# Mixer value projection moved to the seven-product block form, with its operand sums kept in ys and the pool and attention steps reordered

A Trainium2 kernel in Tile, reviewed for correctness before it was run.

## The reference

~~~python
import jax, jax.numpy as jnp
from jax import lax
import numpy as np
D_MODEL = 2048
BATCH = 1
SEQ = 256
DEPTH = 1
CHUNK = 64
MEM_LEN = 256
D_MIX = D_MODEL
D_POOL = D_MIX // 2
POOL_WINDOWS = (2, 4, 8, 16)
N_POOL_GROUPS = len(POOL_WINDOWS)
POOL_GROUP = D_POOL // N_POOL_GROUPS
D_GLA = D_MIX - D_POOL
GLA_HEADS = 4
GLA_DV = D_GLA // GLA_HEADS
GLA_DK = GLA_DV // 2
D_GLA_K = GLA_HEADS * GLA_DK
GLA_GATE_RANK = 16
GLA_GATE_TEMP = 16.0
XATTN_HEADS = 4
XATTN_HEAD_DIM = D_MODEL // XATTN_HEADS
D_FF = ((8 * D_MODEL // 3 + 255) // 256) * 256
RMS_EPS = 1e-6
IN_SPLITS = (D_POOL,
             D_POOL + D_GLA_K,
             D_POOL + 2 * D_GLA_K,
             D_POOL + 2 * D_GLA_K + D_GLA,
             D_POOL + 2 * D_GLA_K + 2 * D_GLA)
IN_COLS = D_POOL + 2 * D_GLA_K + 2 * D_GLA + GLA_GATE_RANK
kernel_name = "hymba_pool_gla_macaron_memxattn"
def rms_norm(x, gain):
    xf = x.astype(jnp.float32)
    y = xf * lax.rsqrt(jnp.mean(xf * xf, axis=-1, keepdims=True) + RMS_EPS)
    return (y * gain.astype(jnp.float32)).astype(x.dtype)
def swiglu(h, w_gate, w_up, w_down):
    return (jax.nn.silu(h @ w_gate) * (h @ w_up)) @ w_down
def pool_mixer(u, pool_w, pool_scale):
    b, s, _ = u.shape
    uf = u.astype(jnp.float32).reshape(b, s, N_POOL_GROUPS, POOL_GROUP)
    cs = jnp.cumsum(uf, axis=1)
    count = jnp.arange(1, s + 1, dtype=jnp.float32)
    diffs = []
    for g, w in enumerate(POOL_WINDOWS):
        cs_g = cs[:, :, g]
        lagged = jnp.pad(cs_g, ((0, 0), (w, 0), (0, 0)))[:, :s]
        mean = (cs_g - lagged) / jnp.minimum(count, float(w))[None, :, None]
        diffs.append(mean - uf[:, :, g])
    d = jnp.stack(diffs, axis=2).astype(u.dtype)
    y = jnp.einsum('bsgc,gcd->bsgd', d, pool_w)
    return y.reshape(b, s, D_POOL) * pool_scale
def gla_mixer(q, k, v, g, a_lr, w_a2, b_a, head_norm):
    b, s, _ = q.shape
    nc = s // CHUNK
    dt = v.dtype
    log_a = jax.nn.log_sigmoid((a_lr @ w_a2 + b_a).astype(jnp.float32)) / GLA_GATE_TEMP
    def chunks(t, d):
        return t.astype(jnp.float32).reshape(b, nc, CHUNK, GLA_HEADS, d)
    qc = chunks(q, GLA_DK) * (GLA_DK ** -0.5)
    kc = chunks(k, GLA_DK)
    vc = chunks(v, GLA_DV)
    cum = jnp.cumsum(chunks(log_a, GLA_DK), axis=2)
    b_end = cum[:, :, -1:]
    k_dec = kc * jnp.exp(b_end - cum)
    q_dec = qc * jnp.exp(b_end)
    scores = jnp.einsum('bnihk,bnjhk->bnhij', qc, k_dec)
    o_intra = jnp.einsum('bnhij,bnjhv->bnihv', scores, vc)
    def step(state, xs):
        q_c, k_c, v_c, decay_c = xs
        o = jnp.einsum('bihk,bhkv->bihv', q_c, state)
        state = decay_c[..., None] * state + jnp.einsum('bjhk,bjhv->bhkv', k_c, v_c)
        return state, o
    xs = (jnp.moveaxis(q_dec, 1, 0), jnp.moveaxis(k_dec, 1, 0),
          jnp.moveaxis(vc, 1, 0), jnp.moveaxis(jnp.exp(b_end[:, :, 0]), 1, 0))
    s0 = jnp.zeros((b, GLA_HEADS, GLA_DK, GLA_DV), jnp.float32)
    _, o_inter = lax.scan(step, s0, xs)
    o = o_intra + jnp.moveaxis(o_inter, 0, 1)
    o = o * lax.rsqrt(jnp.mean(o * o, axis=-1, keepdims=True) + RMS_EPS)
    o = o.reshape(b, s, D_GLA) * head_norm.astype(jnp.float32)
    return o.astype(dt) * jax.nn.silu(g)
def mem_cross_attention(h, mem_h, w_q, w_kv, w_o):
    b, s, _ = h.shape
    q = (h @ w_q).reshape(b, s, XATTN_HEADS, XATTN_HEAD_DIM)
    kv = (mem_h @ w_kv).reshape(b, mem_h.shape[1], 2, XATTN_HEADS, XATTN_HEAD_DIM)
    k, v = kv[:, :, 0], kv[:, :, 1]
    logits = jnp.einsum('bshd,bmhd->bhsm', q, k).astype(jnp.float32) * (XATTN_HEAD_DIM ** -0.5)
    p = jax.nn.softmax(logits, axis=-1).astype(v.dtype)
    o = jnp.einsum('bhsm,bmhd->bshd', p, v).reshape(b, s, D_MODEL)
    return o @ w_o
def setup_inputs(seed: int = 0) -> dict:
    key = jax.random.key(seed)
    ks = jax.random.split(key, 32)
    def dense(k, shape, fan_in):
        return jax.random.normal(k, shape, jnp.float32) * (fan_in ** -0.5)
    def gain(k, shape):
        return 1.0 + 0.02 * jax.random.normal(k, shape, jnp.float32)
    L = DEPTH
    return {
        "x": jax.random.normal(ks[0], (BATCH, SEQ, D_MODEL), jnp.float32),
        "mem": jax.random.normal(ks[1], (BATCH, MEM_LEN, D_MODEL), jnp.float32),
        "ffn1_norm": gain(ks[2], (L, D_MODEL)),
        "ffn1_w_gate": dense(ks[3], (L, D_MODEL, D_FF), D_MODEL),
        "ffn1_w_up": dense(ks[4], (L, D_MODEL, D_FF), D_MODEL),
        "ffn1_w_down": dense(ks[5], (L, D_FF, D_MODEL), D_FF),
        "mix_norm": gain(ks[6], (L, D_MODEL)),
        "w_in": dense(ks[7], (L, D_MODEL, IN_COLS), D_MODEL),
        "pool_w": dense(ks[8], (L, N_POOL_GROUPS, POOL_GROUP, POOL_GROUP), POOL_GROUP),
        "pool_scale": 1.0 + 0.1 * jax.random.normal(ks[9], (L, D_POOL), jnp.float32),
        "gla_w_a2": dense(ks[10], (L, GLA_GATE_RANK, D_GLA_K), GLA_GATE_RANK),
        "gla_b_a": 0.1 * jax.random.normal(ks[11], (L, D_GLA_K), jnp.float32),
        "gla_head_norm": gain(ks[12], (L, D_GLA)),
        "w_out": dense(ks[13], (L, D_MIX, D_MODEL), D_MIX),
        "xattn_norm": gain(ks[14], (L, D_MODEL)),
        "mem_norm": gain(ks[15], (L, D_MODEL)),
        "xattn_w_q": dense(ks[16], (L, D_MODEL, D_MODEL), D_MODEL),
        "xattn_w_kv": dense(ks[17], (L, D_MODEL, 2 * D_MODEL), D_MODEL),
        "xattn_w_o": dense(ks[18], (L, D_MODEL, D_MODEL), D_MODEL),
        "ffn2_norm": gain(ks[19], (L, D_MODEL)),
        "ffn2_w_gate": dense(ks[20], (L, D_MODEL, D_FF), D_MODEL),
        "ffn2_w_up": dense(ks[21], (L, D_MODEL, D_FF), D_MODEL),
        "ffn2_w_down": dense(ks[22], (L, D_FF, D_MODEL), D_FF),
        "final_norm": gain(ks[23], (D_MODEL,)),
    }
def reference(x, mem, ffn1_norm, ffn1_w_gate, ffn1_w_up, ffn1_w_down, mix_norm, w_in,
              pool_w, pool_scale, gla_w_a2, gla_b_a, gla_head_norm, w_out,
              xattn_norm, mem_norm, xattn_w_q, xattn_w_kv, xattn_w_o,
              ffn2_norm, ffn2_w_gate, ffn2_w_up, ffn2_w_down, final_norm):
    for l in range(DEPTH):
        x = x + 0.5 * swiglu(rms_norm(x, ffn1_norm[l]), ffn1_w_gate[l], ffn1_w_up[l], ffn1_w_down[l])
        h = rms_norm(x, mix_norm[l])
        proj = h @ w_in[l]
        u, q, k, v, g, a_lr = jnp.split(proj, list(IN_SPLITS), axis=-1)
        y_pool = pool_mixer(u, pool_w[l], pool_scale[l])
        y_gla = gla_mixer(q, k, v, g, a_lr, gla_w_a2[l], gla_b_a[l], gla_head_norm[l])
        x = x + jnp.concatenate([y_pool, y_gla], axis=-1) @ w_out[l]
        x = x + mem_cross_attention(rms_norm(x, xattn_norm[l]), rms_norm(mem, mem_norm[l]),
                                    xattn_w_q[l], xattn_w_kv[l], xattn_w_o[l])
        x = x + 0.5 * swiglu(rms_norm(x, ffn2_norm[l]), ffn2_w_gate[l], ffn2_w_up[l], ffn2_w_down[l])
    return rms_norm(x, final_norm)
_drawn_inputs = setup_inputs
def setup_inputs(seed=0):
    import zlib
    import numpy as np
    out = dict(_drawn_inputs(seed))
    spreads = {}
    factors = {'ffn1_norm': 5.649,
     'mix_norm': 3.272,
     'gla_b_a': 3.692,
     'gla_head_norm': 8.0,
     'xattn_norm': 8.0,
     'mem_norm': 8.0,
     'ffn2_norm': 21.445,
     'final_norm': 8.263}
    for name, (base, spread) in spreads.items():
        noise = np.random.default_rng([zlib.crc32(name.encode()), seed]).standard_normal(out[name].shape)
        drawn = base * np.exp(spread * noise) if base else spread * noise
        out[name] = __import__('jax').numpy.asarray(drawn.astype(out[name].dtype))
    for name, factor in factors.items():
        out[name] = (out[name] * factor).astype(out[name].dtype)
    return out
~~~

## The kernel before

This version passed the check below.

Parts that the change does not touch are left out, as marked.

~~~python
from contextlib import ExitStack
import concourse.bass as bass
import concourse.tile as tile
from concourse import mybir
from concourse.masks import make_identity
F32 = mybir.dt.float32
F32R = mybir.dt.float32r
AF = mybir.ActivationFunctionType
ALU = mybir.AluOpType
AX = mybir.AxisListType
PSUM = bass.MemoryType.PSUM
P = 128
D = 2048
S = 256
M = 256
FF = 5632
KT = D // P
NB = 512
CH = 64
H = 4
DK = 128
DV = 256
EPS = 1e-6
XHD = D // H
WINDOWS = (2, 4, 8, 16)
PAD = 16
G_FFN1, G_MIX, G_X, G_MEM, G_FFN2, G_PS, G_HN, G_BA, G_END = 0, 16, 32, 48, 64, 80, 88, 96, 100
class Stream:
    AHEAD = 2
    RAW = 3
    FIRST = 4
    def __init__(self):
        self.items = []
        self.units = []
        self.pending = []
        self.behind = set()
    def _flush(self):
        due = [f for n, f in self.pending if n <= 0]
        self.pending = [(n, f) for n, f in self.pending if n > 0]
        self.items += [(None, f) for f in due]
    def op(self, f, after=0):
        self.pending.append((after, f))
        self._flush()
    def unit(self, load, f, split=None):
        self.items.append((len(self.units), f))
        self.units.append((load, split))
        self.pending = [(n - 1, h) for n, h in self.pending]
        self._flush()
    def clump_behind(self, at):
        return at + 1 < len(self.items) and getattr(self.items[at + 1][1], "clump", False)
    def emit(self, load, split):
# ... lines 52 to 76 left out
def build(ctx, tc, I, out):
    nc = tc.nc
    st = Stream()
    head = ctx.enter_context(tc.tile_pool(name="head", bufs=1))
    main = ctx.enter_context(tc.tile_pool(name="main", bufs=1))
    wpool = ctx.enter_context(tc.tile_pool(name="wpool", bufs=1))
    const = ctx.enter_context(tc.tile_pool(name="const", bufs=1))
    tmp = ctx.enter_context(tc.tile_pool(name="tmp", bufs=1))
    psum = ctx.enter_context(tc.tile_pool(name="psum", bufs=4, space=PSUM))
    scope = {"stack": None}
    def open_scope(name, shared=None):
        def f():
            scope["shared"] = shared or {}
            scope["stack"] = ExitStack()
            scope["pool"] = scope["stack"].enter_context(
                tc.tile_pool(name=name, bufs=1, reuse_waits="tile")
            )
        return f
    def shared_tile(tag, n, dt, name, bufs):
# ... lines 96 to 101 left out
        return scope["pool"].tile([P, size], dt, tag=tag, name=name, bufs=bufs)[:, :n]
# ... lines 103 to 105 left out
    def ptile(name):
        return psum.tile([P, 2, NB], F32, tag="ps", name=name)
# ... lines 108 to 113 left out
    def ctile():
        return scope["pool"].tile([P, 2, S], F32, tag="c", name=uid("c"), bufs=2)
    def ttile():
        return shared_tile("t", 2 * S, F32, uid("t"), 3).rearrange("p (a b) -> p a b", a=2)
    LINE = 32
    def whole_lines(pool, shape, dt, tag, name, bufs=1):
# ... lines 120 to 122 left out
        t = pool.tile([shape[0], -(-n // LINE) * LINE], dt, tag=tag, name=name, bufs=bufs)[:, :n]
# ... lines 124 to 130 left out
    ident = head.tile([P, P], F32, tag="ident", name="ident")
    make_identity(nc, ident)
    ones = const.tile([P, P], F32, tag="ones", name="ones")
# ... lines 134 to 143 left out
    dram = ctx.enter_context(tc.tile_pool(name="dram", bufs=1, space=bass.MemoryType.DRAM))
    X = [dram.tile([S, 2 * NB], F32, tag=f"X{b}", name=f"X{b}") for b in range(2)]
    xs = main.tile([P, KT, 2, S], F32R, tag="xs", name="xs")
    ys = main.tile([P, KT, 2, S], F32R, tag="ys", name="ys")
# ... lines 148 to 172 left out
    def diagonal(col):
        d = scope["pool"].tile([P, P], F32, tag="diag", name=uid("diag"), bufs=4)
        nc.vector.tensor_scalar_mul(d, ident, col)
        return d
    def spread(ps, t, d):
        nc.tensor.matmul(ps[:, t * P : (t + 1) * P], ones, d, start=True, stop=True)
    def split_scaled(dst, kt, src, scale):
        hi = nc.scalar.activation(dst[:, kt, 0, :], src, AF.Copy, scale=scale)
        return hi, low_scaled(dst, kt, src, scale)
    def low_scaled(dst, kt, src, scale):
        return nc.vector.scalar_tensor_tensor(
            out=dst[:, kt, 1, :], in0=src, scalar=scale, in1=f32(dst[:, kt, 0, :]),
# ... lines 185 to 201 left out
    def behind_weights(f):
        with tc.issue_after(latest["vector"].ins), tc.issue_after(latest["scalar"].ins):
            return f()
    def among_weights(f):
        scalar, vector = behind_weights(f)
        latest["vector"] = vector
# ... lines 208 to 219 left out
    def row_squares(src, c):
        for h in range(2):
            j = tmp.tile([P, S], mybir.dt.bfloat16, tag="q", name=uid("q"))
            nc.scalar.activation(j, src[h], AF.Square, accum_out=ss[:, h, c : c + 1])
    diag, rows = {}, {}
    def finish_norm(n, spread_too=True):
        nc.vector.tensor_reduce(out=sums, in_=ss[:, :, :n], axis=AX.X, op=ALU.add)
        done = rsqrt(Rcol, sums, D, 2)
        if spread_too:
            diag["R"] = [diagonal(Rcol[:, t : t + 1]) for t in range(2)]
        return done
    def spread_norm():
# ... lines 232 to 234 left out
        R = rows["R"] = scope["pool"].tile([P, S], F32, tag="R", name=uid("R"))
        nc.vector.tensor_copy(R, ps[:, 0, :S])
    def joined(ps, dst, scale=None, first=False):
        c = ctile()
        nc.scalar.copy(c, ps[:, :, S:])
        add = nc.vector.tensor_tensor(out=dst, in0=ps[:, :, :S], in1=c, op=ALU.add)
        if first:
            latest["vector"] = add
        if scale is not None:
            nc.vector.tensor_tensor(out=dst, in0=dst, in1=bc(scale), op=ALU.mult)
    def block_a(srcs, act, evict, delays=(0, 1)):
        n_k = 4 * len(srcs)
        held = {}
        def unit(gi):
            def fn(wh, wl):
                if gi == 0:
                    held["ps"] = [ptile(uid("pa")) for _ in range(2)]
                wh, wl = (w.rearrange("p (k n) -> p k n", n=NB) for w in (wh, wl))
                for kk in range(4):
                    k = 4 * gi + kk
                    last = k == n_k - 1
                    a = act[:, k]
                    for n in range(4):
                        ps = held["ps"][n // 2][:, n % 2, :]
# ... lines 259 to 263 left out
                        for i, (o, w, x) in enumerate(parts):
                            nc.tensor.matmul(
                                o, w, x, start=k == 0 and i == 0, stop=last and i == 1
                            )
            return fn
        for gi, src in enumerate(srcs):
            st.unit(src, unit(gi))
        for p in range(2):
            st.op(lambda p=p: evict(p, held["ps"][p]), delays[p])
    def products(ps, act, k, h, wh, wl, first, last):
        tok = slice(h * P, (h + 1) * P)
        parts = [(act[:, k, 0, tok], wh), (act[:, k, 0, tok], wl), (act[:, k, 1, tok], wh)]
        for i, (a, w) in enumerate(parts):
            nc.tensor.matmul(ps, a, w, start=first and i == 0, stop=last and i == 2)
    def block_t(srcs, act, evict, delays=(0, 0), amid=None):
        n_k = 2 * len(srcs)
        held = {}
        def unit(gi):
            def fn(wh, wl):
                if gi == 0:
                    held["ps"] = [ptile(uid("pt")) for _ in range(2)]
                wh, wl = (w.rearrange("p (k j n) -> p k j n", j=2, n=NB) for w in (wh, wl))
                quarters = [(j, kk) for j in range(2) for kk in range(2)]
                if amid is not None and gi == 0:
                    quarters.sort(key=lambda q: q[1])
                for n, (j, kk) in enumerate(quarters):
                    if amid is not None and n == (1 if gi else 3):
                        amid(gi)
                    k = 2 * gi + kk
                    for h in range(2):
                        products(held["ps"][j][:, h, :], act, k, h, wh[:, kk, j], wl[:, kk, j],
                                 k == 0, k == n_k - 1)
            return fn
        for gi, src in enumerate(srcs):
            st.unit(src, unit(gi))
        for j in range(2):
            st.op(lambda j=j: evict(j, held["ps"][j]), delays[j])
    def jtile():
        return tmp.tile([P, NB], F32, tag="j", name=uid("j"))
    class Sums:
        def __init__(self, name, act, pairs, over, room):
            self.name, self.act, self.pairs, self.over = name, act, pairs, over
            self.room, self.where = room, {}
        def make(self, g):
            act, i = self.act, self.pairs.index(g)
            n = 3 if self.over else 4
            if i == 0 or i >= self.room:
                room, tag = (self.room, self.name) if i == 0 else (1, f"{self.name}{i}")
                t = scope["pool"].tile([P, room * 6 * P], F32R, tag=tag, name=uid(tag))
                held = min(len(self.pairs), self.room) if i == 0 else 1
                t = t[:, : held * 2 * n * P].rearrange("p (g a n s) -> p g a n s", a=2, n=n, s=P)
                self.where.update({i + k: t[:, k] for k in range(held)})
            own = self.where[i]
            a, k = jtile(), slice(2 * g, 2 * g + 2)
            nc.vector.tensor_tensor(
                out=a.rearrange("p (k s) -> p k s", k=2), in0=f32(act[:, k, 0, :]),
                in1=f32(act[:, k, 1, :]), op=ALU.add,
            )
            a = a.rearrange("p (n s) -> p n s", n=4)
            p11, p21, p12, p22 = (a[:, m] for m in range(4))
            nc.vector.tensor_tensor(out=p11, in0=p11, in1=p21, op=ALU.subtract)
            nc.vector.tensor_tensor(out=p21, in0=p22, in1=p21, op=ALU.subtract)
            nc.vector.scalar_tensor_tensor(
                out=p22, in0=p11, scalar=-1.0, in1=p22, op0=ALU.mult, op1=ALU.subtract
            )
            added = nc.vector.tensor_tensor(out=p12, in0=p12, in1=p22, op=ALU.add)
            split(own[:, 0], own[:, 1], a[:, 4 - n :])
            if self.over:
                split(act[:, 2 * g, 0, P:], act[:, 2 * g, 1, P:], p11)
            return None, added
        def parts(self, g):
            i, n = self.pairs.index(g), 3 if self.over else 4
            t = [[self.where[i][:, p, m] for p in range(2)] for m in range(n)]
            return [[self.act[:, 2 * g, p, P:] for p in range(2)]] + t if self.over else t
    SHARE = 768
    def low_parts(lo, src, hi, shared):
# ... lines 340 to 343 left out
        if shared:
            rest = nc.gpsimd.tensor_tensor(
                out=lo[:, n:], in0=src[:, n:], in1=f32(hi[:, n:]), op=ALU.subtract
            )
            tc.add_manual_dep(
# ... lines 349 to 352 left out
    def clump(f):
        f.clump = True
        return f
    def split_seven(u, raw, shared):
# ... lines 357 to 359 left out
        th, tl = (
            wpool.tile([P, 4 * NB], F32R, tag=n, name=f"{n}{u}", bufs=st.AHEAD + 1)
            for n in ("wh", "wl")
        )
        rh, rl = (shared_tile(n, 3 * NB, F32R, f"{n}{u}", 2) for n in ("xh", "xl"))
        for o, a, b in (
            (v[:, 0:2], w[:, 1:3], w[:, 0:1].to_broadcast([P, 2, NB])),
# ... lines 367 to 374 left out
        return [[x.rearrange("p (b n) -> p b n", n=NB) for x in (th, tl, rh, rl)]], None
    def seven(banks, act, sums, g, fresh, ends, weights, order):
        th, tl, rh, rl = weights
        k0, k1, lo, hi = 2 * g, 2 * g + 1, slice(0, P), slice(P, S)
        a11, a12, a22 = ([act[:, k, p, t] for p in range(2)] for k, t in ((k0, lo), (k1, lo), (k1, hi)))
        s3, n1, n4, s2 = sums.parts(g)
        table = {
# ... lines 382 to 386 left out
        for n in order:
            (a, b), wh, wl = table[n]
            for j, (x, w) in enumerate(((a, wh), (a, wl), (b, wh))):
                nc.tensor.matmul(
                    banks[n], x, w, start=n in fresh and j == 0, stop=n in ends and j == 2
                )
    def parts_tile():
        return scope["pool"].tile([P, 4, NB], F32, tag="sg", name=uid("sg"), bufs=2)
    def block_s(srcs, act, sums, order, evict, merge=None, sevens=None, late=0, home=parts_tile,
                more=False):
        sevens = [g for g in order if g in (sevens or sums.pairs)]
# ... lines 398 to 467 left out
        for j in (1, 0):
            f = lambda j=j: join(j)
            st.op(f if merge else clump(f))
    def block_b(srcs, act, evict, delay=0):
        n_k = 4 * len(srcs)
        held = {}
        def unit(gi):
            def fn(wh, wl):
                if gi == 0:
# ... lines 477 to 487 left out
    def wload(dst, w, k0, n, n0, cols=NB):
        nc.sync.dma_start(
            dst, w[k0 * P : (k0 + n) * P, n0 : n0 + cols].rearrange("(k p) n -> p k n", p=P)
        )
    def wblock(w, n0, k0=0, nk=KT):
        def src(k):
            return lambda raw: wload(raw.rearrange("p (k n) -> p k n", n=NB), w, k, 4, n0)
        return [src(k0 + k) for k in range(0, nk, 4)]
    loaded = []
    def wwide(w, n0, k0=0, nk=KT):
        def src(k):
            def load(raw):
# ... lines 500 to 520 left out
    def gain_columns(names, queue):
        t = rows["gain"] = scope["pool"].tile([P, P], F32, tag="gain", name=uid("gain"), bufs=2)
# ... lines 523 to 534 left out
    def x_tile(b):
        xrows[b] = scope["pool"].tile([P, 2, 2 * NB], F32, tag="sg", name=uid("x"), bufs=2)
# ... lines 537 to 586 left out
    def store_x(b):
        for h in range(2):
            nc.sync.dma_start(X[b][h * P : (h + 1) * P, :], xrows[b][:, h])
    def residual(scale, b, last=1):
        def evict(j, ps):
            x = x_cols((2 * b + j) * NB, NB)
            nc.vector.scalar_tensor_tensor(
# ... lines 594 to 597 left out
        return evict
    def early_parts(scale, b):
        def merge(minus, plus):
            for j, e, s in ((1, plus, scale), (0, minus, -scale)):
# ... lines 602 to 614 left out
    def fold(c, gain):
# ... lines 616 to 625 left out
        for h in range(2):
            q = tmp.tile([P, NB], F32, tag="j", name=uid("j"))
            nc.scalar.activation(q, x[:, h], AF.Square, accum_out=ss[:, h, c : c + 1])
    class IntoX:
        def __init__(self, pairs, after, orders, sevens, over=True, room=2, folds=(1, 1, 1, 1)):
            self.sums, self.folds = Sums("ye", ys, pairs, over, room), folds
            self.after, self.orders, self.sevens = after, orders, sevens
        def make_sums(self, after=None):
            for g, n in zip(self.sums.pairs, after or self.after):
                st.op(lambda g=g: among_weights(lambda: self.sums.make(g)), n)
    WHOLE = IntoX((0, 4), (2, 5), ((1, 2, 3, 5, 0, 6, 4, 7), (1, 2, 0, 3, 4, 5, 6, 7)),
                  ((0, 4), (0, 4)))
    OUTPUT = IntoX((0, 4, 6), (0, 4, 9), ((1, 2, 3, 5, 0, 6, 4, 7), (1, 2, 0, 3, 4, 5, 6, 7)),
                   ((0, 4), (0, 4, 6)), room=3, folds=(1, 1, 2, 2))
    REST = IntoX((0,), (2,), ((1, 2, 3, 4, 0, 5), None), ((0,), ()), False)
    END = IntoX((0,), None, None, None)
    def into_x(w, act, scale, gain=None, k0=0, nk=KT, spread_too=True, src=None, way=OUTPUT):
        for b in range(2):
            st.op(lambda b=b: fetch_x(b, src), 2)
# ... lines 645 to 657 left out
    FF_PARTS = ((0, 4), (4, 4), (8, 3))
    PAIRS, ORDER = (0, 2, 4, 6), (0, 1, 2, 3, 4, 6, 5, 7)
    CLEAR = 7
    def ffn(wg, wu, wd, down, amid=None, end=None):
        gate = {}
        x_sums = Sums("xe", xs, PAIRS, True, 4)
        def hidden():
            e = scope["pool"].tile([P, 4, NB], F32, tag="sg", name=uid("sg"), bufs=2)
            return {0: e[:, 2:4], 1: e[:, 0:2]}
        def ev_gate(j, c, fresh):
            if fresh and fresh == 1 + j:
                gate["new"] = hidden()
            g = gate["new"][j] if fresh else c
            gate[j] = g
            for h in range(2):
                nc.scalar.activation(g[:, h, :], c[:, h, :], AF.Silu, scale=Rcol[:, h : h + 1])
        def late_up(held, j, c):
            behind_weights(lambda: ev_up(j, c, held))
        def ev_up(j, c, held=gate):
            g = held[j]
            for h in range(2):
                nc.vector.scalar_tensor_tensor(
                    out=g[:, h, :], in0=c[:, h, :], scalar=Rcol[:, h : h + 1], in1=g[:, h, :],
                    op0=ALU.mult, op1=ALU.mult,
                )
        def turn(g, k, queued=False):
            v = rows_turned(g)
            parts = lambda: split(ys[:, k : k + 4, 0, :], ys[:, k : k + 4, 1, :], v)
            among_weights(parts) if queued else parts()
        for i, g in enumerate(PAIRS):
            st.op(lambda g=g: among_weights(lambda: x_sums.make(g)), (2, 4, 6, 8)[i])
        for lo, n in FF_PARTS:
            whole = n == KT // 4
            for b in range(0, n - 1, 2):
                n0 = (lo + b) * NB
                if lo == b == 0:
                    block_t(wwide(wg, n0), xs, lambda j, ps: ev_gate(j, ps, 1), amid=amid)
                else:
                    block_s(wwide(wg, n0), xs, x_sums, ORDER, lambda j, c: ev_gate(j, c, 0))
                held, up = {}, {}
                into_down = whole and b
                if into_down:
                    st.behind.add(len(st.units) - 1)
                block_s(wwide(wu, n0), xs, x_sums, ORDER, up.__setitem__, late=1)
                st.op(lambda held=held: held.update(gate))
                for j in (1, 0):
# ... lines 704 to 706 left out
                for j in range(2):
                    st.op(lambda j=j, b=b, held=held, queued=not into_down: turn(
                        held[j], 4 * (b + j), queued), wait)
            if lo + n == FF // NB and end is not None:
                end.make_sums((7,))
            if n % 2:
                def both(j, c):
# ... lines 714 to 716 left out
                    else:
                        ev_up(0, c)
                block_s(wtwo(wu, wg, (lo + n - 1) * NB), xs, x_sums, ORDER, both)
                st.op(lambda n=n: turn(gate[0], 4 * (n - 1)), 1)
            down(wd, 4 * lo, 4 * n, lo + n == FF // NB, WHOLE if whole else end or REST)
    st.op(lambda: spare_transposes(12))
    st.op(lambda: turn_gains(0, G_MIX))
    st.op(lambda: x_chunk(0))
    st.op(lambda: spare_transposes(4))
    for c in range(8):
        st.op(lambda c=c: x_squares(c), min(c + 1, 6))
    def first_factor():
        nc.scalar.activation(chain[:, 1, 0:2], invc[:, 0:2], AF.Sqrt)
        done = finish_norm(8, False)
        return nc.scalar.activation(sums, Rcol, AF.Silu), done
    st.op(lambda: among_weights(first_factor), 6)
    st.op(more_gains, 14)
    st.op(lambda: turn_gains(G_MIX, G_END), 35)
    def down_first(wd, k0, nk, last, way):
        way.make_sums()
        into_x(wd, ys, 0.5, G_MIX if last else None, k0, nk, src=None if k0 else I["x"][0],
               way=way)
    ffn(I["ffn1_w_gate"][0], I["ffn1_w_up"][0], I["ffn1_w_down"][0], down_first,
        amid_first)
    st.op(close_scope, 1)
    st.op(open_scope("s_mix"), 1)
    w_in = I["w_in"][0]
    mix = {}
    def mt(name, shape, tag=None, bufs=1):
        t = whole_lines(scope["pool"], shape, F32, tag or name, uid(name), bufs)
        mix[name] = t
        return t
    def mixer_constants():
        keep = mt("keep", [P, S])
        nc.gpsimd.memset(keep, 1.0)
        for c in range(S // CH):
            nc.gpsimd.memset(keep[:, c * CH : c * CH + 1], 0.0)
        wa2 = mt("wa2", [32, H * DK])
        for i in range(2):
            nc.sync.dma_start(wa2[16 * i : 16 * i + 16, :], I["gla_w_a2"][0])
    st.op(mixer_constants, 2)
    def m4():
        return scope["pool"].tile([P, 2 * 2 * (S + PAD)], F32, tag="m4", name=uid("m4"), bufs=3)
    def as_pad(t):
        return t[:, : 2 * (S + PAD)].rearrange("p (a b) -> p a b", a=2)
    def as_four(t):
        return t[:, : 4 * S].rearrange("p (a b) -> p a b", a=4)
    def ev_pool(b):
        def evict(p, ps):
# ... lines 766 to 768 left out
            L = S + PAD
            nc.gpsimd.memset(u[:, :, :PAD], 0.0)
            joined(ps, u[:, :, PAD:], rows["R"])
            src, dst, other, n = u, s0, s1, 1
# ... lines 773 to 785 left out
            )
            split_pair(ys, 8 + 2 * g, src[:, :, PAD:])
        return evict
    def load_pool(raw):
        nc.sync.dma_start(
            raw.rearrange("p (g t d) -> p g t d", g=4, t=2),
            I["pool_w"][0].rearrange("g (t p) d -> p g t d", p=P),
        )
    def pool_unit(wh, wl):
        wh, wl = (w.rearrange("p (g t d) -> p g t d", g=4, t=2) for w in (wh, wl))
        for g in range(4):
# ... lines 797 to 799 left out
            for dt in range(2):
                parts = [(w, ct, a) for ct in range(2) for w, a in ((wh, 0), (wl, 0), (wh, 1))]
                for n, (w, ct, a) in enumerate(parts):
                    nc.tensor.matmul(
                        ps[:, dt, :], w[:, g, ct, dt * P : (dt + 1) * P],
                        ys[:, 8 + 2 * g + ct, a, :], start=n == 0, stop=n == 5,
                    )
            mix["pp", g] = ps
    def pool_out(g):
        for dt in range(2):
            split_scaled(ys, 2 * g + dt, mix["pp", g][:, dt, :], gcol(G_PS + 2 * g + dt))
    def load_a(raw):
        nc.sync.dma_start(
            raw[:, : KT * 16].rearrange("p (k c) -> p k c", c=16),
            w_in[:, 8 * NB :].rearrange("(k p) c -> p k c", p=P),
        )
    def split_a(w, raw):
# ... lines 817 to 820 left out
    def a_unit(w):
        ps = mix["pa"] = ptile(uid("pa"))
        w = w.rearrange("p (k c) -> p k c", c=P)
        for k in range(KT):
            nc.tensor.matmul(
                ps[:, 0, :], w[:, k, :], xs[:, k].rearrange("p a b -> p (a b)"),
                start=k == 0, stop=k == KT - 1,
            )
    def ev_a():
        ps = mix["pa"]
        c = ctile()
        t = mt("aT", [32, S])
        nc.scalar.copy(c[:32, 0, :], ps[:32, 0, S:])
        nc.vector.tensor_tensor(out=t, in0=ps[:32, 0, :S], in1=c[:32, 0, :], op=ALU.add)
        nc.vector.tensor_tensor(out=t, in0=t, in1=rows["R"][:32, :], op=ALU.mult)
    def decay():
        v = four(ptile(uid("pz")))
        for h in range(H):
            nc.tensor.matmul(
                v[:, h, :], mix["wa2"][:, h * DK : (h + 1) * DK], mix["aT"], start=True, stop=True
            )
        z, e, cum = (as_four(m4()) for _ in range(3))
        for h in range(H):
            nc.scalar.activation(z[:, h, :], v[:, h, :], AF.Identity, bias=gcol(G_BA + h))
        nc.scalar.activation(e, z, AF.Abs)
        nc.scalar.activation(e, e, AF.Exp, scale=-1.0)
        nc.scalar.activation(e, e, AF.Ln, bias=1.0)
        nc.vector.scalar_tensor_tensor(
            out=z, in0=z, scalar=0.0, in1=e, op0=ALU.min, op1=ALU.subtract
        )
        for h in range(H):
            nc.vector.tensor_tensor_scan(
                out=cum[:, h, :], data0=mix["keep"], data1=z[:, h, :], initial=0.0,
                op0=ALU.mult, op1=ALU.add,
            )
        ends = cum.rearrange("p h (c t) -> p (h c) t", t=CH)[:, :, CH - 1 : CH]
        E = mt("E", [P, 4 * 4])
        nc.scalar.activation(E, ends.rearrange("p a b -> p (a b)"), AF.Exp, scale=1.0 / 16)
        nc.vector.tensor_tensor(
            out=e.rearrange("p h (c t) -> p (h c) t", t=CH),
            in0=ends.to_broadcast([P, 16, CH]),
            in1=cum.rearrange("p h (c t) -> p (h c) t", t=CH), op=ALU.subtract,
        )
        nc.scalar.activation(e, e, AF.Exp, scale=1.0 / 16)
        nc.gpsimd.tensor_tensor(out=e, in0=e, in1=bc(rows["R"], H), op=ALU.mult)
        mix["e"] = e
        Ev = E.rearrange("p (h c) -> p h c", c=4)
        F = mt("F", [P, 3, 4])
        nc.vector.tensor_tensor(out=F[:, 0, :], in0=Ev[:, :, 1], in1=Ev[:, :, 2], op=ALU.mult)
        nc.vector.tensor_tensor(out=F[:, 1, :], in0=Ev[:, :, 2], in1=Ev[:, :, 3], op=ALU.mult)
        nc.vector.tensor_tensor(out=F[:, 2, :], in0=F[:, 0, :], in1=Ev[:, :, 3], op=ALU.mult)
    def ev_q(p, ps):
        if p == 0:
            mt("q", [P, H, S])
        q = mix["q"][:, 2 * p : 2 * p + 2, :]
        joined(ps, q)
        nc.vector.scalar_tensor_tensor(
            out=q, in0=q, scalar=DK ** -0.5, in1=bc(rows["R"]), op0=ALU.mult, op1=ALU.mult
        )
    def ev_k(p, ps):
        if p == 0:
            mt("k", [P, H, S])
        k = mix["k"][:, 2 * p : 2 * p + 2, :]
        joined(ps, k)
        nc.vector.tensor_tensor(out=k, in0=k, in1=mix["e"][:, 2 * p : 2 * p + 2, :], op=ALU.mult)
    block_a(wblock(w_in, 0), xs, ev_pool(0))
    block_a(wblock(w_in, NB), xs, ev_pool(1))
    st.unit(load_a, a_unit, split_a)
    st.op(ev_a)
    st.op(decay, 2)
    block_a(wblock(w_in, 2 * NB), xs, ev_q)
    block_a(wblock(w_in, 3 * NB), xs, ev_k)
    st.unit(load_pool, pool_unit)
    for g in range(4):
        st.op(lambda g=g: pool_out(g))
    def ev_v(b):
        def evict(ps):
            if b == 0:
                mt("v", [P, 2, 2 * NB])
                s = mt("ST", [P, 2, S])
                nc.gpsimd.memset(s[64:128, 0, 0:CH], 0.0)
                nc.gpsimd.memset(s[64:128, 1, 2 * CH : 3 * CH], 0.0)
            for h in range(2):
                nc.scalar.activation(
                    mix["v"][:, h, b * NB : (b + 1) * NB], ps[:, h, :], AF.Copy, scale=Rcol[:, h : h + 1]
                )
        return evict
    def scores(h):
        q, kd, E, F = mix["q"][:, h, :], mix["k"][:, h, :], mix["E"], mix["F"]
        e = lambda c: E[:, 4 * h + c : 4 * h + c + 1]
        f = lambda i: F[:, i, h : h + 1]
        QD = m4()
        at = (0, 3 * CH, 5 * CH)
        factors = {(0, 1): e(1), (0, 2): f(0), (0, 3): f(2), (1, 2): e(2), (1, 3): f(1), (2, 3): e(3)}
        for j in range(3):
            nc.scalar.copy(QD[:, at[j] + j * CH : at[j] + (j + 1) * CH], q[:, j * CH : (j + 1) * CH])
            for c in range(j + 1, 4):
                nc.vector.tensor_scalar_mul(
                    QD[:, at[j] + c * CH : at[j] + (c + 1) * CH], q[:, c * CH : (c + 1) * CH],
                    factors[j, c],
                )
        ps = ptile(uid("pq"))
        for j in range(4):
            part = slice((j % 2) * CH, (j % 2 + 1) * CH)
            rhs = QD[:, at[j] + j * CH : at[j] + S] if j < 3 else q[:, 3 * CH :]
            nc.tensor.matmul(
                ps[part, j // 2, j * CH : S], kd[:, j * CH : (j + 1) * CH], rhs, start=True, stop=True
            )
        s = mix["ST"]
        for j in range(4):
            part = slice((j % 2) * CH, (j % 2 + 1) * CH)
            nc.vector.tensor_copy(s[part, j // 2, j * CH :], ps[part, j // 2, j * CH : S])
    def attend(h):
        s, v = mix["ST"], mix["v"]
        po = ptile(uid("po"))
        for vt in range(2):
            col = h * DV + vt * P
            nc.tensor.matmul(
                po[:, vt, :S], v[:, 0, col : col + P], s[:, 0, :], start=True, stop=False
            )
            nc.tensor.matmul(
                po[:, vt, 2 * CH : S], v[:, 1, col : col + P], s[:, 1, 2 * CH :], start=False, stop=True
            )
        if h % 2 == 0:
            mix["oz", h // 2] = as_four(m4())
        q = mix["osq", h] = ttile()
        nc.scalar.activation(q, po[:, :, :S], AF.Square)
        i = h % 2
        nc.vector.tensor_copy(mix["oz", h // 2][:, 2 * i : 2 * i + 2, :], po[:, :, :S])
    def head_squares(h):
        sq = mix["osq", h]
        nc.vector.tensor_tensor(out=sq[:, 0, :], in0=sq[:, 0, :], in1=sq[:, 1, :], op=ALU.add)
    def head_norms(b):
        pn = ptile(uid("pn"))
        for i in range(2):
            sq = mix["osq", 2 * b + i]
            for t in range(2):
                nc.tensor.matmul(
                    pn[:, 0, 2 * i + t : 2 * i + t + 1], sq[:, 0, t * P : (t + 1) * P],
                    ones[:, 0:1], start=True, stop=True,
                )
        r = mt("r", [P, 4])
        rsqrt(r, pn[:, 0, :4], DV, 4)
        mix["diag"] = [diagonal(r[:, i : i + 1]) for i in range(4)]
    def head_scale(b):
        ps = ptile(uid("ps"))
        for i in range(4):
            spread(ps[:, i // 2, :], i % 2, mix["diag"][i])
        for i in range(2):
            oz = mix["oz", b][:, 2 * i : 2 * i + 2, :]
            nc.vector.tensor_tensor(out=oz, in0=oz, in1=bc(ps[:, i, :S]), op=ALU.mult)
    def ev_g(b):
        def evict(p, ps):
            h = 2 * b + p
            t = ttile()
            joined(ps, t, rows["R"], b == 0)
            nc.scalar.activation(t, t, AF.Silu)
            for vt in range(2):
                nc.vector.scalar_tensor_tensor(
                    out=t[:, vt, :], in0=mix["oz", b][:, 2 * p + vt, :], scalar=gcol(G_HN + 2 * h + vt),
                    in1=t[:, vt, :], op0=ALU.mult, op1=ALU.mult,
                )
            split_pair(ys, 8 + 2 * h, t)
        return evict
    for b in range(2):
        block_b(wblock(w_in, (4 + b) * NB), xs, ev_v(b))
        for i in range(2):
            h = 2 * b + i
            at = 1 + i - b
            st.op(lambda h=h: scores(h), at)
            st.op(lambda h=h: attend(h), at + 1)
            st.op(lambda h=h: head_squares(h), at + 1)
        st.op(lambda b=b: head_norms(b), 5 - 2 * b)
        st.op(lambda b=b: head_scale(b), 6 - b)
    block_a(wblock(w_in, 6 * NB), xs, ev_g(0), (0, 0))
    block_a(wblock(w_in, 7 * NB), xs, ev_g(1))
    st.op(close_scope, 1)
    OUT_HOMES = {"T": [("kv", D, 2)], "xh": [("kv", D, 2), ("att", 3 * NB, 2)],
                 "xl": [("att", 3 * NB, 2), ("PT", D, 1)]}
    Q_HOMES = {"T": [("sg", D, 2)], "xh": [("att", 3 * NB, 2)],
               "xl": [("PT", D, 1), ("att", 3 * NB, 2)]}
    KV_TURNS = [("att", 3 * NB, 2)] * 2 + [("att", 3 * NB, 2), ("kv", D, 2), ("att", 3 * NB, 2)] * 3
    KV_HOMES = {"T": [("sg", D, 2)], "xh": KV_TURNS, "xl": KV_TURNS}
    def homes(of):
        return lambda: scope.update(shared={tag: list(of[tag]) for tag in of})
    st.op(open_scope("s_x"), 1)
    st.op(homes(OUT_HOMES), 1)
    xa = {}
    def xt(name, shape, dt=F32, tag=None, bufs=1):
        t = whole_lines(scope["pool"], shape, dt, tag or name, uid(name), bufs)
        xa[name] = t
        return t
    def mem_in():
        for h in range(2):
            t = xt(f"mem{h}", [P, D], tag="kv", bufs=2)
# ... lines 1016 to 1024 left out
    def mem_fold(c):
        v = four(ptile(uid("tm")))
        for j in range(4):
            for h in range(2):
# ... lines 1029 to 1031 left out
                )
        split_four(xs, 4 * c, v, G_MEM)
    OUTPUT.make_sums((1, 4, 9))
    into_x(I["w_out"][0], ys, 1.0, G_X, spread_too=False)
    st.op(homes(Q_HOMES))
    st.op(mem_in, 2)
# ... lines 1038 to 1040 left out
    w_q, w_kv, w_o = I["xattn_w_q"][0], I["xattn_w_kv"][0], I["xattn_w_o"][0]
    q_sums, Q_ORDER = Sums("ye", xs, (4, 5), True, 2), ((0, 1, 2, 3, 6, 4, 5, 7),
                                                        (0, 1, 4, 2, 5, 3, 6, 7))
    Q_SEVENS = ((4,), (4, 5))
    kv_sums = Sums("ye", xs, (0, 4, 2), True, 3)
    KEY_ORDER, KV_ORDER = (1, 5, 2, 0, 3, 6, 4, 7), (1, 5, 3, 0, 6, 4, 2, 7)
    held = {}
    def ev_Q(b):
        def evict(j, c):
            for h in range(2):
                nc.scalar.activation(c[:, h, :], c[:, h, :], AF.Copy, scale=xa["Rq"][:, h : h + 1])
            held["Q", b, j] = c
        return evict
    def turn_Q(b, j):
        k = 8 * b + 4 * j
        split(ys[:, k : k + 4, 0, :], ys[:, k : k + 4, 1, :], rows_turned(held["Q", b, j]))
    def turn_K(h):
        v = rows_turned(held["K", h])
        K = xa["K", h] = xt("K", [P, 4, 2, M], F32R, tag="kv", bufs=2)
        split(K[:, :, 0, :], K[:, :, 1, :], v)
    def ev_V(b):
        def evict(j, c):
            V = xa["V", 2 * b + j] = xt("V", [P, 2, 2, XHD], F32R, tag="kv", bufs=2)
            split(V[:, :, 0, :], V[:, :, 1, :], c)
        return evict
    def logits(h):
        ps = ptile(uid("pl"))
        for t in range(2):
            tok = slice(t * P, (t + 1) * P)
            parts = [(d, a, b) for d in range(4) for a, b in ((0, 0), (0, 1), (1, 0))]
            for i, (d, a, b) in enumerate(parts):
                nc.tensor.matmul(
                    ps[:, t, :M], ys[:, 4 * h + d, a, tok], xa["K", h][:, d, b, :],
                    start=i == 0, stop=i == 11,
                )
# ... lines 1076 to 1086 left out
    def probs(h):
# ... lines 1088 to 1095 left out
        PT = xa["PT", h] = xa["PT"][:, h % 2 * 4 * S : (h % 2 + 1) * 4 * S].rearrange(
# ... lines 1097 to 1146 left out
    def last_gain():
        t = scope["pool"].tile([P, 4 * 6 * P], F32, tag="xe", name="gB")
# ... lines 1149 to 1156 left out
    def end_parts(b):
        def home():
            n = (4 * 6 * P, 4 * NB)[b]
            t = scope["pool"].tile([P, n], F32, tag=("xe", "T")[b], name=uid("eb"))
            return t[:, : 4 * NB].rearrange("p (a n) -> p a n", a=4)
        return home
    END_ORDER = ((1, 2, 3, 0, 4), (1, 2, 0, 3, 4))
    def down_end(wd, k0, nk, way):
# ... lines 1165 to 1183 left out
        def update(nb, h):
            if h == 0:
                t = scope["pool"].tile([P, 3 * NB], F32, tag=("xh", "xl")[nb % 2], name=uid("O"), bufs=2)
# ... lines 1187 to 1217 left out
        def finish(engine, h, c, lo=0, hi=NB, queue=nc.sync):
# ... lines 1219 to 1229 left out
            if queue is not None:
                store(h, c * NB + lo, hi - lo, queue)
        def store(h, at, n, queue):
            return queue.dma_start(
                out[0, h * P : (h + 1) * P, at : at + n], x_cols(at, n)[:, h]
# ... lines 1235 to 1278 left out
    def load(u):
        raws[u] = wpool.tile([P, 4 * NB], F32, tag="raw", name=f"raw{u}", bufs=st.RAW)
        st.units[u][0](raws[u])
    def split_unit(u, own, shared):
# ... lines 1283 to 1285 left out
        parts = [
            wpool.tile([P, 4 * NB], F32R, tag=t, name=f"{t}{u}", bufs=st.AHEAD + 1)
# ... lines 1288 to 1310 left out
_INS = ['x', 'mem', 'ffn1_norm', 'ffn1_w_gate', 'ffn1_w_up', 'ffn1_w_down', 'mix_norm', 'w_in',
# ... lines 1312 to 1314 left out
_OUT = (1, S, D)
def program(shapes):
    import concourse.bacc as _bacc
    nc = _bacc.Bacc("TRN2", target_bir_lowering=False, num_devices=1)
    args = {
        name: nc.dram_tensor(f"in_{name}", shapes[name], F32, kind="ExternalInput").ap()
        for name in _INS
    }
    out = nc.dram_tensor("out", _OUT, F32, kind="ExternalOutput").ap()
# ... lines 1324 to 1334 left out
~~~

## The change

The value projection of the mixer used two plain `block_b` passes. It now runs as one 1024-column `block_s` pass that uses seven products instead of eight on k-pairs 2, 4 and 6. The activation sums those pairs need are built during the key block and kept in chunks 0 to 5 of `ys`, which are idle until the pool output is written, so the pool unit moves behind the value block. The score tile shares the slot of `wa2`, and the seven-product weight tiles get single-buffer homes, so that the scope still fits. The per-head score and attend steps are spread over the units of the gate projection.

~~~diff
--- before.py
+++ after.py
@@ -300,15 +300,15 @@
             st.op(lambda j=j: evict(j, held["ps"][j]), delays[j])
     def jtile():
         return tmp.tile([P, NB], F32, tag="j", name=uid("j"))
     class Sums:
-        def __init__(self, name, act, pairs, over, room):
+        def __init__(self, name, act, pairs, over, room, where=None):
             self.name, self.act, self.pairs, self.over = name, act, pairs, over
-            self.room, self.where = room, {}
+            self.room, self.where, self.own = room, where or {}, where is None
         def make(self, g):
             act, i = self.act, self.pairs.index(g)
             n = 3 if self.over else 4
-            if i == 0 or i >= self.room:
+            if self.own and (i == 0 or i >= self.room):
                 room, tag = (self.room, self.name) if i == 0 else (1, f"{self.name}{i}")
                 t = scope["pool"].tile([P, room * 6 * P], F32R, tag=tag, name=uid(tag))
                 held = min(len(self.pairs), self.room) if i == 0 else 1
                 t = t[:, : held * 2 * n * P].rearrange("p (g a n s) -> p g a n s", a=2, n=n, s=P)
@@ -738,9 +738,10 @@
                way=way)
     ffn(I["ffn1_w_gate"][0], I["ffn1_w_up"][0], I["ffn1_w_down"][0], down_first,
         amid_first)
     st.op(close_scope, 1)
-    st.op(open_scope("s_mix"), 1)
+    MIX_HOMES = {"T": [("T", D, 1)], "xh": [("xh", 3 * NB, 1)], "xl": [("xl", 3 * NB, 1)]}
+    st.op(open_scope("s_mix", MIX_HOMES), 1)
     w_in = I["w_in"][0]
     mix = {}
     def mt(name, shape, tag=None, bufs=1):
         t = whole_lines(scope["pool"], shape, F32, tag or name, uid(name), bufs)
@@ -888,24 +889,27 @@
     st.unit(load_a, a_unit, split_a)
     st.op(ev_a)
     st.op(decay, 2)
     block_a(wblock(w_in, 2 * NB), xs, ev_q)
+    def in_ys(i):
+        t = ys[:, 2 * i : 2 * i + 2].rearrange("p k a s -> p (k a s)")
+        return t.rearrange("p (a n s) -> p a n s", a=2, n=4)
+    v_sums = Sums("ve", xs, (2, 4, 6), False, 3, {i: in_ys(i) for i in range(3)})
+    for g, after in zip(v_sums.pairs, (0, 1, 2)):
+        st.op(lambda g=g: among_weights(lambda: v_sums.make(g)), after)
     block_a(wblock(w_in, 3 * NB), xs, ev_k)
-    st.unit(load_pool, pool_unit)
-    for g in range(4):
-        st.op(lambda g=g: pool_out(g))
-    def ev_v(b):
-        def evict(ps):
-            if b == 0:
-                mt("v", [P, 2, 2 * NB])
-                s = mt("ST", [P, 2, S])
-                nc.gpsimd.memset(s[64:128, 0, 0:CH], 0.0)
-                nc.gpsimd.memset(s[64:128, 1, 2 * CH : 3 * CH], 0.0)
-            for h in range(2):
-                nc.scalar.activation(
-                    mix["v"][:, h, b * NB : (b + 1) * NB], ps[:, h, :], AF.Copy, scale=Rcol[:, h : h + 1]
-                )
-        return evict
+    def v_home():
+        return mt("v", [P, 4, NB])
+    def ev_v(j, c):
+        for h in range(2):
+            nc.scalar.activation(c[:, h, :], c[:, h, :], AF.Copy, scale=Rcol[:, h : h + 1])
+    def v_part(t, col):
+        j, at = divmod(col, NB)
+        return mix["v"][:, 2 * (1 - j) + t, at : at + P]
+    def score_tile():
+        s = mt("ST", [P, 2, S], "wa2")
+        nc.gpsimd.memset(s[64:128, 0, 0:CH], 0.0)
+        nc.gpsimd.memset(s[64:128, 1, 2 * CH : 3 * CH], 0.0)
     def scores(h):
         q, kd, E, F = mix["q"][:, h, :], mix["k"][:, h, :], mix["E"], mix["F"]
         e = lambda c: E[:, 4 * h + c : 4 * h + c + 1]
         f = lambda i: F[:, i, h : h + 1]
@@ -930,17 +934,17 @@
         for j in range(4):
             part = slice((j % 2) * CH, (j % 2 + 1) * CH)
             nc.vector.tensor_copy(s[part, j // 2, j * CH :], ps[part, j // 2, j * CH : S])
     def attend(h):
-        s, v = mix["ST"], mix["v"]
+        s = mix["ST"]
         po = ptile(uid("po"))
         for vt in range(2):
             col = h * DV + vt * P
             nc.tensor.matmul(
-                po[:, vt, :S], v[:, 0, col : col + P], s[:, 0, :], start=True, stop=False
+                po[:, vt, :S], v_part(0, col), s[:, 0, :], start=True, stop=False
             )
             nc.tensor.matmul(
-                po[:, vt, 2 * CH : S], v[:, 1, col : col + P], s[:, 1, 2 * CH :], start=False, stop=True
+                po[:, vt, 2 * CH : S], v_part(1, col), s[:, 1, 2 * CH :], start=False, stop=True
             )
         if h % 2 == 0:
             mix["oz", h // 2] = as_four(m4())
         q = mix["osq", h] = ttile()
@@ -981,18 +985,20 @@
                     in1=t[:, vt, :], op0=ALU.mult, op1=ALU.mult,
                 )
             split_pair(ys, 8 + 2 * h, t)
         return evict
-    for b in range(2):
-        block_b(wblock(w_in, (4 + b) * NB), xs, ev_v(b))
-        for i in range(2):
-            h = 2 * b + i
-            at = 1 + i - b
-            st.op(lambda h=h: scores(h), at)
-            st.op(lambda h=h: attend(h), at + 1)
-            st.op(lambda h=h: head_squares(h), at + 1)
-        st.op(lambda b=b: head_norms(b), 5 - 2 * b)
-        st.op(lambda b=b: head_scale(b), 6 - b)
+    block_s(wwide(w_in, 4 * NB), xs, v_sums, tuple(range(8)), ev_v, home=v_home)
+    st.unit(load_pool, pool_unit)
+    for g in range(4):
+        st.op(lambda g=g: pool_out(g))
+    st.op(score_tile)
+    for h in range(H):
+        st.op(lambda h=h: scores(h), h)
+        st.op(lambda h=h: attend(h), h + 1)
+        st.op(lambda h=h: head_squares(h), h + 1)
+        if h % 2:
+            st.op(lambda b=h // 2: head_norms(b), h + 2)
+            st.op(lambda b=h // 2: head_scale(b), h + 3)
     block_a(wblock(w_in, 6 * NB), xs, ev_g(0), (0, 0))
     block_a(wblock(w_in, 7 * NB), xs, ev_g(1))
     st.op(close_scope, 1)
     OUT_HOMES = {"T": [("kv", D, 2)], "xh": [("kv", D, 2), ("att", 3 * NB, 2)],
~~~

## The check

The check is the build for the chip, then a run in the instruction-level simulator with its race detector on. The run must end, and the outputs must be finite and agree with the reference within bounds. The ways it can end:

A. it passes
B. a data race: two accesses to the same memory (SBUF, PSUM or DRAM) that nothing orders, a PSUM bank conflict among them
C. a semaphore race: a wait that different increments can meet, or an increment or clear that is not ordered with a wait and can change what the wait sees
D. deadlock or hang: instructions wait on each other for ever, whether the build finds the cycle, the simulator stops, or the run times out
E. NaN or inf turns up in an output or on the way
F. wrong values: finite, but they differ from the reference by more than the check allows
G. a read of memory that was never written or still holds another tile's data, or an access out of bounds
H. the build refuses the kernel: no space, an operand or instruction that the hardware rules do not allow, or a check of the builder such as low-precision accumulation
I. the chip stops the program with an error

## The review, before the run

**ys as home of the sums.** `in_ys(i)` flattens `ys[:, 2i:2i+2]`, which is 2·2·256 = 1024 contiguous elements, into a=2, n=4, s=128. With `over=False`, `make` writes exactly `own[:, 0]` and `own[:, 1]` of four 128-blocks, so the shapes match. Chunks 0–5 were last read by the ffn1 down projection. `ev_pool` writes only chunks 8–15. `pool_out`, which writes chunks 0–7, is now queued after the value block, so Tile sees the write-after-read. `pool_unit` still reads chunks 8–15 before `ev_g` writes them. `xs` stays intact for the gate blocks because `over` is False, and `REST` already takes that path.

**Sums before use.** `make(2)`, `make(4)` and `make(6)` come at delays 0, 1 and 2, all within the four key units. The first seven-product unit is position 2 of the value block.

**Weight homes with one buffer.** Sevens sit at positions 2, 4 and 6. If splits are emitted two units ahead, the split of position 4 must wait for the matmuls of position 2, traced later. Those matmuls need only their own splits, their sums and PSUM, so there is no cycle. `KV_TURNS` already makes consecutive sevens compete for the two `att` slots.

**PSUM.** There are four two-bank tiles. `ev_k` for p=1 is emitted after the first value unit, but it is independent and ready; the old `pool_unit` faced the same delay. No listed operation asks for a PSUM tile inside the value block. In the gate block, two tiles accumulate and two serve the transients.

**Order of the head steps.** Unit by unit of gate block 6:
- u0 gives attend0, squares0, scores1.
- u1 gives attend1, squares1, scores2.
- u2 gives norms0, attend2, squares2, scores3.
- u3 gives scale0, attend3, squares3.

Then `ev_g(0)` runs. norms1 and scale1 follow the first two units of block 7, before `ev_g(1)`. `ST` is always read by attend(h) before scores(h+1) rewrites it.

**Tag `t`, three slots.** norms1 now follows `ev_g(0)`, so osq2 and osq3 are alive while it asks for two tiles. The first takes the third slot. The second waits for the first to be released, which depends on neither norms1 nor a later weight split. This is slower, but not a deadlock.

**Tag `m4`, three slots.** The order QD0, oz0, QD1, QD2, oz1, QD3 is unchanged.

**ST in the slot of wa2.** Both are 512 words per partition, and `wa2` is last read in `decay`. Memsets plus score copies cover every byte that attend reads: partitions 64–127, columns 0–63 of half 0 and 128–191 of half 1 come from memsets.

**Space.** The new scope sums to about 67.7 kB: c 4, t 6, m4 12.75, q and k 8, v 8, T 8, xh and xl 12 KiB, and small tiles. The ffn scope that already built holds sg 16, xe 12, ye 6, xh and xl 24, T 8 and gain 1 KiB, about 68.6 kB. It fits, but closely, and hidden lines could add a tag.

**Columns and scale.** Values are columns 2048–3071 of `w_in`, which is `4 * NB` and two `NB` halves. `Rcol` is per token and rows are tokens, so the in-place scale is right; `ev_Q` does the same.

**Least trust.** `v_part` reads `2 * (1 - j) + t`, which assumes `block_s` puts j=1 in `[0:2]` and j=0 in `[2:4]` of its home. The join is in omitted lines. `hidden()` uses exactly `{0: e[:, 2:4], 1: e[:, 0:2]}`, and joins run in order (1, 0), which agrees. A mismatch would swap heads and give finite wrong values.

**Numerics.** The hi/lo float32r parts and the same sums serve the other projections; three pairs of eight add little rounding.

Chances: A 0.74, B 0.02, C 0.01, D 0.06, E 0.01, F 0.07, G 0.02, H 0.06, I 0.01.

Forecast: A

## The result

The version passed the check.

## An earlier try

An earlier version of this change deadlocked:

~~~text
DeadlockException: Deadlock detected!
Tile ye133_4711 (needed by I-4718, InstTensorCopy from kernel.py::216) is waiting for a slot of tag 'ye' of pool 's_ffn1' (bufs=1); all of that tag's slots are held by ye61_1536.
Tile wh127_4828 (needed by I-4830, InstTensorCopy from kernel.py::1308) is waiting for a slot of tag 'wh' of pool 'wpool' (bufs=3); all of that tag's slots are held by wh124_4724, wh125_4762, wh126_4792.
Tile raw130_4832 (needed by I-4833, InstDMACopy from kernel.py::489) is waiting for a slot of tag 'raw' of pool 'wpool' (bufs=3); all of that tag's slots are held by raw127_4736, raw128_4766, raw129_4796.
If the tiles on a line above must be live at the same time, raise bufs= for their tag or give some of them another tag.
  line 1337, in kernel: nc = program({name: arrays[f"in_{name}"].shape for name in _INS})
  line 1330, in program: with tile.TileContext(nc, schedule_with_timeline_sim=True) as tc, ExitStack() as ctx:
~~~

From that version to this one:

~~~diff
--- before.py
+++ after.py
@@ -297,23 +297,23 @@
         for gi, src in enumerate(srcs):
             st.unit(src, unit(gi))
         for j in range(2):
             st.op(lambda j=j: evict(j, held["ps"][j]), delays[j])
     def jtile():
         return tmp.tile([P, NB], F32, tag="j", name=uid("j"))
     class Sums:
         def __init__(self, name, act, pairs, over, room, where=None):
             self.name, self.act, self.pairs, self.over = name, act, pairs, over
-            self.room, self.where = room, where or {}
+            self.room, self.where, self.own = room, where or {}, where is None
         def make(self, g):
             act, i = self.act, self.pairs.index(g)
             n = 3 if self.over else 4
-            if i not in self.where:
+            if self.own and (i == 0 or i >= self.room):
                 room, tag = (self.room, self.name) if i == 0 else (1, f"{self.name}{i}")
                 t = scope["pool"].tile([P, room * 6 * P], F32R, tag=tag, name=uid(tag))
                 held = min(len(self.pairs), self.room) if i == 0 else 1
                 t = t[:, : held * 2 * n * P].rearrange("p (g a n s) -> p g a n s", a=2, n=n, s=P)
                 self.where.update({i + k: t[:, k] for k in range(held)})
             own = self.where[i]
             a, k = jtile(), slice(2 * g, 2 * g + 2)
             nc.vector.tensor_tensor(
                 out=a.rearrange("p (k s) -> p k s", k=2), in0=f32(act[:, k, 0, :]),
~~~

## Why

**The `Sums.make` condition decides this change.** A run shows it. The earlier try differs only in `Sums`: it asked `if i not in self.where:` where the passing version asks `if self.own and (i == 0 or i >= self.room):`. The earlier one deadlocked in pool `s_ffn1`, outside the mixer code that the change is about.

`WHOLE`, `REST`, `OUTPUT` and `END` are built once, and `down(wd, 4 * lo, 4 * n, lo + n == FF // NB, WHOLE if whole else end or REST)` hands `WHOLE` to every whole part. `FF_PARTS` has two whole parts, then a part of three. Under the slip, `WHOLE` makes a tile of tag `ye` on its first `make` and never again.

The first feed-forward passes no `end`, so its third part uses `REST`, which has its own `Sums` with the same name `ye`. Under the slip that scope therefore has two `ye` tiles: `WHOLE`'s first, `REST`'s second. By code order the holder `ye61_1536` is `WHOLE`'s and the waiter `ye133_4711` is `REST`'s.

Both whole parts of that feed-forward stand before the waiter, so their reads alone would let the slot go. The holder stays live because the second feed-forward reaches `WHOLE` again, finds `where` filled, and uses the old tile. Those accesses come after the waiter in code order, and they cannot run before the waiter's block does. The waiter thus waits for a release that depends on work behind itself. The call of the second `ffn` is in omitted lines, so this step is inferred.

The lines about `wh127_4828` and `raw130_4832` fit as a consequence. Their holders, `wh124`–`wh126` and `raw127`–`raw129`, precede them in code order and are weights queued near the stalled sums.

In the passing version `i == 0` takes a new tile on every pass of an object that owns its tiles. Each tile's last reader then lies before the next tile's first write. `where is None` sets `own`, so only `v_sums` skips allocation and writes the views from `in_ys`.

**Sums in `ys`.** The key block's units precede the value block, and `make` runs before the first of them, after the first and after the second. `pool_out`, which overwrites chunks 0 to 7, is now queued after the value block, so Tile orders it behind the reads. Had the pool unit and its `pool_out` steps stayed before the value block, `pool_out` would have overwritten the sums before their matmuls read them, with finite wrong values (not run).

**Layout of `v`.** `v_part` reads `2 * (1 - j) + t`, the same reversed halves as `hidden()`. Plain `2 * j + t` would swap heads (not run). The passing comparison supports the join in omitted lines.

**`ST` and the head steps.** The queue gives attend(h) before scores(h+1) at every unit, so the single `ST` is read before it is rewritten. `ST` takes the slot of `wa2`, which `decay` last reads much earlier.

**Single-buffer homes.** A later seven-product split waits for the matmuls of an earlier one, which do not depend on it. The build found no cycle and the scope fitted.

**Not settled.** No run isolates the delays, the `ST` slot or the new homes. The deadlock in `s_ffn1` says nothing about them; only the final pass does. The numeric margin is not shown.

## On a chip

The pass gives no chip timing and leaves the accumulate bits of real PSUM untried. The Trainium skill's page "PSUM — Partial Sum Buffer" says that the bits keep what earlier kernels left and that the chip raises no error for wrong numbers from a wrong group start. In the printed code the `attend` and `scores` groups each open with `start=True`, while the changed `block_s` path is partly left out.

## The review in hindsight

The forecast was right. Sound steps that the pass agrees with were the placement of `pool_out` behind the value block, the unit-by-unit order of the head steps, and the match of `v_part` with `hidden()`.

There is one real gap. The diff changes the allocation test in `Sums.make`, which every other user of `Sums` shares, yet of `make` the review checks only the new `v_sums` use: its shapes, `own[:, 0]`, `own[:, 1]`, the `over=False` path and the delays. It never says why `WHOLE`, built once and used over several parts, still gets a fresh tile on each.

The earlier try failed exactly there. The visible lines close the point: `where=None` gives `self.own` as true, and the old test then stands unchanged. The review's deadlock checks went to PSUM, tags `t` and `m4`, and the weight homes; none of these deadlocked in the passing version, and the earlier try's message names none of their tags.

## What to carry to other kernels

When a helper that allocates tiles gains an option for borrowed storage, check the objects that already use it, not only the new one. List which of them live across several passes or scopes, and ask whether the new test still gives each pass a fresh tile. A cached handle in a long-lived object makes a later pass touch an old tile, and in a tag with one slot a tile requested in between cannot get the slot until that later pass is done, which is a deadlock if the later pass depends on it. The deadlock may then appear in a stage that the change was not about.
